# A change to a kernel

A Trainium2 kernel in raw Bass. Each change is traced through the code before it is run; then its result is given, and at the end why.

## The inputs

From the reference program:

~~~python
D_MODEL = 1024
BATCH = 1
SEQ = 512
DEPTH = 2
N_MIXERS = 2
N_RET_LAYERS = (DEPTH + 1) // 2
N_CONV_LAYERS = DEPTH // 2
RET_HEADS = 4
RET_DK = 256
RET_DV = 512
RET_QK = RET_HEADS * RET_DK
RET_V = RET_HEADS * RET_DV
RET_IN = 2 * RET_QK + 2 * RET_V
RET_CHUNK = 128
ROPE_BASE = 10000.0
CONV_WIDTH = 31
MOE_GROUPS = 4
MOE_EXPERTS_PER_GROUP = 8
MOE_EXPERTS = MOE_GROUPS * MOE_EXPERTS_PER_GROUP
MOE_TOPK = 2
MOE_FF = 512
MOE_BLOCK = 128
NORM_EPS = 1e-6
kernel_name = "hybrid_retention_conformer_hmoe"
_drawn_inputs = setup_inputs
def setup_inputs(seed: int = 0) -> dict:
    key = jax.random.key(seed)
    ks = iter(jax.random.split(key, 32))
    D = D_MODEL
    f32 = jnp.float32
    def nrm(shape, scale):
        return jax.random.normal(next(ks), shape, f32) * scale
    x = jax.random.normal(next(ks), (BATCH, SEQ, D), f32)
    offs = jax.random.randint(next(ks), (BATCH, 1), 0, 1024, dtype=jnp.int32)
    positions = (jnp.arange(SEQ, dtype=jnp.int32)[None, :] + offs).astype(jnp.int32)
    return {
        "x": x,
        "positions": positions,
        "norm_mix_g": 1.0 + nrm((DEPTH, D), 0.01),
        "norm_ffn_g": 1.0 + nrm((DEPTH, D), 0.01),
        "ret_w_in": nrm((N_RET_LAYERS, D, RET_IN), D ** -0.5),
        "ret_head_g": 1.0 + nrm((N_RET_LAYERS, RET_V), 0.01),
        "ret_w_out": nrm((N_RET_LAYERS, RET_V, D), RET_V ** -0.5),
        "conv_w_pw1": nrm((N_CONV_LAYERS, D, 2 * D), D ** -0.5),
        "conv_b_pw1": nrm((N_CONV_LAYERS, 2 * D), 0.01),
        "conv_w_dw": nrm((N_CONV_LAYERS, CONV_WIDTH, D), CONV_WIDTH ** -0.5),
        "conv_b_dw": nrm((N_CONV_LAYERS, D), 0.01),
        "conv_ln_g": 1.0 + nrm((N_CONV_LAYERS, D), 0.01),
        "conv_ln_b": nrm((N_CONV_LAYERS, D), 0.01),
        "conv_w_pw2": nrm((N_CONV_LAYERS, D, D), D ** -0.5),
        "conv_b_pw2": nrm((N_CONV_LAYERS, D), 0.01),
        "moe_w_rg": nrm((DEPTH, D, MOE_GROUPS), D ** -0.5),
        "moe_b_rg": nrm((DEPTH, MOE_GROUPS), 0.01),
        "moe_w_re": nrm((DEPTH, D, MOE_EXPERTS), D ** -0.5),
        "moe_b_re": nrm((DEPTH, MOE_EXPERTS), 0.01),
        "moe_w_gate": nrm((DEPTH, MOE_EXPERTS, D, MOE_FF), D ** -0.5),
        "moe_w_up": nrm((DEPTH, MOE_EXPERTS, D, MOE_FF), D ** -0.5),
        "moe_w_down": nrm((DEPTH, MOE_EXPERTS, MOE_FF, D), MOE_FF ** -0.5),
        "final_norm_g": 1.0 + nrm((D,), 0.01),
    }
def setup_inputs(seed=0):
    import zlib
    import numpy as np
    out = dict(_drawn_inputs(seed))
    spreads = {}
    factors = {'ret_head_g': 12.794,
     'conv_b_pw1': 3.908,
     'conv_b_dw': 3.539,
     'conv_ln_g': 33.315,
     'conv_ln_b': 32.31,
     'conv_b_pw2': 21.432,
     'moe_b_rg': 15.118,
     'final_norm_g': 32.057,
     'norm_ffn_g': 5.572,
     'moe_b_re': 4.593}
    for name, (base, spread) in spreads.items():
        noise = np.random.default_rng([zlib.crc32(name.encode()), seed]).standard_normal(out[name].shape)
        drawn = base * np.exp(spread * noise) if base else spread * noise
        out[name] = jnp.asarray(drawn.astype(out[name].dtype))
    for name, factor in factors.items():
        out[name] = (out[name] * factor).astype(out[name].dtype)
    return out
~~~

## The kernel

This version passes the check below. Parts that the changes do not touch are left out, as marked.

~~~python
from contextlib import ExitStack
import numpy as np
import concourse.bass as bass
from concourse import mybir
ALU = mybir.AluOpType
ACT = mybir.ActivationFunctionType
F32 = mybir.dt.float32
F32R = mybir.dt.float32r
I32 = mybir.dt.int32
U32 = mybir.dt.uint32
AX = mybir.AxisListType.X
P = 128
S = 512
D = 1024
NT = S // P
KT = D // P
HEADS, DK, DV = 4, 256, 512
QK, RV = HEADS * DK, HEADS * DV
WIDTH = 31
PAD = WIDTH - 1
# ... lines 21 to 25 left out
BLK = 32
QW = D // 4
GRP = 8
NBLK = 72
# ... lines 30 to 33 left out
NWT = 4
TILES = 8
C_ID, C_TRI, C_ONE, C_IOTA, C_MOD = 0, 128, 256, 384, 456
C_INV, C_QOFF, C_REV4, C_REV32, C_A = 584, 585, 586, 590, 622
C_EYE, NCONST = 630, 662
G_MIX, G_FFN, G_HEAD, B_PW1, B_DW, LN_G, LN_B, W_DW = 0, 16, 32, 48, 64, 72, 80, 88
NPAR = W_DW + KT * WIDTH
DEPTH = 3
# ... lines 42 to 49 left out
class Link:
    def __init__(self, eng, sem):
        self.eng, self.sem, self.n = eng, sem, 0
    def sent(self, ins):
        ins.then_inc(self.sem, 1)
        self.n = self.n + 1
    def wait(self):
        self.eng.wait_ge(self.sem, self.n)
# ... lines 58 to 60 left out
def program(nc, x_in, pos_in, const_in, decay_in, par_in, w_qk, w_v, w_g, w_out, w_pw1, w_pw2, b_pw2,
            w_router, b_router, w_gu0, w_gu1, w_down, g_final, out):
    with ExitStack() as ctx:
        def sb(name, shape, dt=F32):
            return ctx.enter_context(nc.sbuf_tensor(name, shape, dt))
        def sem(name):
            return ctx.enter_context(nc.semaphore(name))
        def sems(name, n):
            return [sem(f"{name}{i}") for i in range(n)]
        def next_tensor():
            return -(-nc.sbuf_base // 32) * 32
        ps = ctx.enter_context(nc.psum_tensor("ps", [P, 8, 512], F32))
        ring_at = next_tensor()
        ring = sb("ring", [P, NSLOT, SLOT])
        x = sb("x", [P, NT, D])
        hT_at = next_tensor()
        hT = sb("hT", [P, KT, S])
        area_a_at = next_tensor()
        area_a = sb("area_a", [P, 4096])
        area_b_at = next_tensor()
        area_b = sb("area_b", [P, KT * (S + PAD)])
        area_c_at = next_tensor()
        area_c = sb("area_c", [P, 6144])
        trig_at = next_tensor()
        trig = sb("trig", [P, 2, S])
        const = sb("const", [P, NCONST])
        par = sb("par", [P, NPAR])
        wr = sb("wr", [P, NL, KT, NG + NE])
        bias_2 = sb("bias_2", [P, D])
        bias_r = sb("bias_r", [P, NL, NG + NE])
        small = sb("small", [P, 64])
        counting = sb("counting", [P, 2, P], F32R)
        cum = sb("cum", [P, NE + 2], I32)
        idx = sb("idx", [P, NBLK], I32)
        idx_s = sb("idx_s", [P, GRP], I32)
        wts = sb("wts", [P, 2, NT])
        pos = sb("pos", [P, 2 * NT])
        both_hot = sb("both_hot", [P, 2 * NT, BLK])
        block_rows = sb("block_rows", [P, NT, BLK])
        hg = sb("hg", [P, QW])
# ... lines 101 to 106 stand in the diff
        hT_hi = over("hT_hi", [P, KT, S], hT_at, 0)
        w_hi = over("w_hi", [P, NWT, 512], ring_at, 4 * SLOT)
        w_lo = over("w_lo", [P, NWT, 512], ring_at, 4 * SLOT + NWT * 512)
        hT_lo = over("hT_lo", [P, KT, S], ring_at, 5 * SLOT)
        oT_hi = over("oT_hi", [P, NT, S], area_a_at, 2048)
        oT_lo = over("oT_lo", [P, NT, S], area_c_at, 2048)
# ... lines 113 to 117 left out
        ones = const[:, C_ONE:C_ONE + P]
        eps = small[:, 0:1]
        ss = small[:, 4:8]
        rt = small[:, 8:12]
        rstd = small[:, 12:16]
        group_exp = small[:, 48:64]
        expert_exp = small[:, 16:20]
        x_rstd, x_rstd2, x_eps, x_ss, x_rt = (small[:, n:n + 4] for n in range(20, 40, 4))
# ... lines 126 to 129 left out
        diag_more = trig[:, :, :].rearrange("p a (m i) -> p (a m) i", i=BLK)
        v = area_b[:, 0:2048].rearrange("p (j s) -> p j s", j=NT)
        sg = area_b[:, 2048:4096].rearrange("p (j s) -> p j s", j=NT)
        uT = area_b[:, :].rearrange("p (c s) -> p c s", c=KT)
        qT = area_c[:, 0:1024].rearrange("p (d s) -> p d s", d=2)
        kT = area_c[:, 1024:2048].rearrange("p (d s) -> p d s", d=2)
        tmp = area_c[:, 2048:4096].rearrange("p (d s) -> p d s", d=4)
        ang, turns, low, wrap = (tmp[:, n, :] for n in range(4))
        sin, cos = trig[:, 0, :], trig[:, 1, :]
        decay = area_c[:, 4096:6144].rearrange("p (h s) -> p h s", h=HEADS)
# ... lines 140 to 146 stand in the diff
                 hT[:, 0:4, :].rearrange("p k s -> p (k s)"), hT[:, 4:8, :].rearrange("p k s -> p (k s)")]
        room = area_c[:, route_at:route_at + GRP * QW]
        logitsT = area_c[0:NG + NE, route_at:route_at + S]
# ... lines 150 to 159 left out
        count, blocks, upto = room[:, 1832:1864].bitcast(I32), room[:, 1864:1896], room[:, 1896:1928]
        places = [ring[:, n, :] for n in range(NSLOT)] + \
            [area_c[:, 0:SLOT], area_b[:, 0:SLOT], hT[:, :, :].rearrange("p k s -> p (k s)")]
# ... lines 163 to 168 stand in the diff
        decay_loaded = sem("decay_loaded")
        par_loaded = sem("par_loaded")
        router_loaded = sem("router_loaded")
        pos_loaded = sem("pos_loaded")
        gfin_loaded = sem("gfin_loaded")
        y_loaded = [sems(f"y_loaded{l}_", NT) for l in range(NL)]
        out_stored = sem("out_stored")
        dve_link = sem("dve_link")
        act_link = sem("act_link")
        root_ready = sem("root_ready")
        x_root_ready, x_scale_ready = sem("x_root_ready"), sem("x_scale_ready")
        xn_ready = sem("xn_ready")
        hT_mm = sem("hT_mm")
        hT_even = sem("hT_even")
        hT_odd = sem("hT_odd")
        hi_ready, lo_ready, tile_used = sem("hi_ready"), sem("lo_ready"), sem("tile_used")
        hThi_ready, hTlo_ready, oTlo_ready = sem("hThi_ready"), sem("hTlo_ready"), sem("oTlo_ready")
        combined = sem("combined")
        trig_arg = sem("trig_arg")
        trig_ready = sem("trig_ready")
        sc_mm, pv_mm, tr_mm = (sem(n) for n in ("sc_mm", "pv_mm", "tr_mm"))
        rot_ready, sT_ready, on_ready, x_added = (
            sem(n) for n in ("rot_ready", "sT_ready", "on_ready", "x_added"))
# ... lines 192 to 202 stand in the diff
            return sems(name, NL)
        wts_ready, rstd_ready, logitT_ready, logitT_mm, logit_mm, exp_arg, exp_ready, onehot_ready, rank_mm, cum_ready, spread_ready, idx_mm, idx_ready = (
            both(n) for n in ("wts_ready", "rstd_ready", "logitT_ready", "logitT_mm", "logit_mm", "exp_arg", "exp_ready", "onehot_ready", "rank_mm", "cum_ready",
# ... lines 206 to 221 left out
        pw1_tiles = 4 * TILES
        def diagonal(c, n):
            return diag[:, c, n, :] if n < DIAGS else diag_more[:, (n - DIAGS) * KT + c, :]
        def tile_column(output, k):
            return (k % 4) * D + (k // 4) * 512 if output else k * 512
# ... lines 227 to 229 left out
        def _(sp):
# ... lines 231 to 237 left out
            sp.dma_start(area_b[:, 0:S].bitcast(I32), pos_in.partition_broadcast(P)).then_inc(pos_loaded, 16)
# ... lines 239 to 255 left out
            def first_experts(l, tiles):
                sources = [(w_gu0, 0), (w_gu1, 0), (w_down, 0), (w_gu0, 1), (w_gu1, 1), (w_down, 1)]
                for s, (w, e) in enumerate(sources):
                    if s < 4:
                        sp.wait_ge(lo_ready, tiles[s])
                    elif s == 4:
                        sp.wait_ge(tile_used, NWT + tiles[4])
                    load_slot(s, w[l, e])
            first_experts(0, [ret_tiles - n * TILES for n in (3, 2, 1, 0, 0)])
            for l in range(NL):
# ... lines 266 to 310 left out
                if l == 0:
                    for n in range(2):
                        sp.wait_ge(lo_ready, ret_tiles + (n + 1) * TILES)
                        load_slot(n, w_pw2[n])
# ... lines 315 to 320 stand in the diff
                    load_slot(6, w_gu0[1, 2])
                    load_slot(7, w_gu1[1, 2])
                    sp.wait_ge(lo_ready, split + TILES)
# ... lines 324 to 326 left out
                    sp.wait_ge(tile_used, NWT + split + 2 * TILES)
# ... lines 328 to 334 left out
        def _(pool):
# ... lines 336 to 339 left out
            with pool.Fori(0, HEADS) as h:
                for s in range(4):
                    for k in range(TILES):
                        split_lo(4 * TILES * h + (s * TILES + k), k % NWT, s, tile_column(s == 3, k))
            scatter_bound = pool.to_reg(8 * S - 1)
            for l in range(NL):
                def scatter(b):
                    pool.indirect_dma_start(
                        y_dram[l], bass.IndirectOffsetOnAxis(ap=idx_s[:, b:b + 1].bitcast(U32), axis=0),
                        y_out[:, b, :], None, bounds_check=scatter_bound, oob_is_err=False) \
# ... lines 350 to 362 stand in the diff
                total = pool.value_load(cum[0:1, NE:NE + 1], min_val=NE, max_val=NBLK - GRP)
                steps = pool.value_load(cum[0:1, NE + 1:NE + 2], min_val=NE // GRP - 1, max_val=NBLK // GRP - 2)
                with pool.Fori(0, steps) as g:
# ... lines 366 to 387 left out
        def _(act):
            link = Link(act, act_link)
            def norm_roots(n, x_ready):
                for i in range(NT):
                    x_ready(i)
                    link.done(nc.scalar.activation(xn[:, i, :], x[:, i, :], ACT.Square, accum_out=ss[:, i:i + 1]))
                    nc.scalar.activation(rt[:, i:i + 1], ss[:, i:i + 1], ACT.Sqrt, bias=eps,
                                         scale=1.0 / D).then_inc(root_ready, 1)
# ... lines 396 to 398 left out
            def norm_hi(n, m, gain):
                for k in range(KT):
                    act.wait_ge(hT_mm, KT * n + k + 1)
                    nc.scalar.activation(hT_hi[:, k, :], ps[:, k, :], ACT.Copy,
                                         scale=par[:, gain + k:gain + k + 1]).then_inc(hThi_ready, 1)
# ... lines 404 to 431 left out
            act.dma_start(par[:, :], par_in).then_inc(par_loaded, 16)
            act.wait_ge(par_loaded, 16)
            norm_hi(0, 0, G_MIX)
            for h in range(HEADS):
# ... lines 436 to 441 left out
                if h == 0:
                    for i in range(NT):
                        act.wait_ge(x_loaded[i], 16)
                        link.sent(nc.scalar.activation(xn[:, i, :], x[:, i, :], ACT.Square,
# ... lines 446 to 448 left out
                    nc.scalar.activation(x_rt, x_ss, ACT.Sqrt, bias=eps, scale=1.0 / D).then_inc(x_root_ready, 1)
                split(0, NWT, TILES)
# ... lines 451 to 456 left out
                split(2, 0, NWT)
                act.wait_ge(tile_used, 4 * TILES * h + (2 * TILES + NWT))
                if h == 0:
                    act.wait_ge(x_scale_ready, 1)
                for i in range(NT):
                    nc.scalar.activation(v[:, i, :], ps[:, B + i, :], ACT.Copy, scale=x_rstd2[:, i:i + 1]) \
                        .then_inc(v_ready, 1)
                split(2, NWT, TILES)
                act.wait_ge(slot_loaded[3], 16 * h + 16)
                split(3, 0, NWT)
                act.wait_ge(tile_used, 4 * TILES * h + (3 * TILES + NWT))
                for i in range(NT):
                    nc.scalar.activation(sg[:, i, :], ps[:, A + i, :], ACT.Silu, scale=x_rstd[:, i:i + 1]) \
                        .then_inc(sg_ready, 1)
                for i in range(NT):
                    act.wait_ge(pv_mm, 4 * h + (i + 1))
                    nc.scalar.activation(squares[:, i, :], ps[:, B + i, :], ACT.Square,
                                         accum_out=ss[:, i:i + 1]).then_inc(act_head, 1)
                    act.wait_ge(act_head, 4 * h + (i + 1))
                    nc.scalar.activation(rt[:, i:i + 1], ss[:, i:i + 1], ACT.Sqrt, bias=x_eps[:, i:i + 1],
                                         scale=1.0 / DV).then_inc(oroot_ready, 1)
                for f in range(NT):
                    act.wait_ge(tr_mm, 4 * h + (f + 1))
                    nc.scalar.activation(oT_hi[:, f, :], ps[:, A + f, :], ACT.Copy,
                                         scale=par[:, 4 * h + G_HEAD + f:4 * h + G_HEAD + f + 1]).then_inc(oT_ready, 1)
                split(3, NWT, TILES)
            turned_x(1)
# ... lines 484 to 489 stand in the diff
                for n in range(first, last):
                    if n % TILES == 0:
                        s = n // TILES % 4
                        act.wait_ge(slot_loaded[s], expert_base(1, s) - in_conv[s] + (16 if n < pw1_tiles else 32))
                    split_hi(ret_tiles + n, n % NWT, n // TILES % 4, tile_column(False, n % TILES))
            split_conv(0, TILES)
            for j in range(4):
                split_conv((j + 1) * TILES, (j + 1) * TILES + NWT)
                act.wait_ge(tile_used, ret_tiles + (j + 1) * TILES + NWT)
                for c in (2 * j, 2 * j + 1):
                    if c >= 2:
                        act.wait_ge(u_ready, c - 1)
                    nc.scalar.activation(sig[:, c % 2, :], ps[:, 4 * (j % 2) + 2 + c % 2, :], ACT.Sigmoid,
# ... lines 503 to 518 stand in the diff
                                     scale=par[:, LN_G + k:LN_G + k + 1]).then_inc(zh_ready, 1)
                act.wait_ge(zh_ready, k + 1)
                nc.scalar.copy(hT_hi[:, k, :], z[:, k, :]).then_inc(hThi_ready, 1)
            split_conv(pw1_tiles + NWT, pw1_tiles + 2 * TILES)
# ... lines 523 to 526 left out
            norm_roots(3, lambda i: act.wait_ge(combined, NT + i + 1))
        @block.tensor
        def _(pe):
# ... lines 530 to 536 left out
            def turn_x(added, count):
                for k in range(KT):
                    for i in range(NT):
                        if k == 0:
                            pe.wait_ge(added, count - NT)
                        elif k == KT // 2:
                            pe.wait_ge(added, count - NT + i + 1)
                        last = nc.tensor.transpose(ps[:, k, i * P:(i + 1) * P], x[:, i, k * P:(k + 1) * P], ident)
                    last.then_inc(hT_mm, 1)
            def stay_awake(bank, times):
                for _ in range(times):
                    nc.tensor.matmul(ps[:, bank, :], ident, const[:, 0:512], start=True, stop=True)
# ... lines 549 to 552 left out
            def product(number, bank, weights_stand, operand=None, begin=True, last=True, tiles=range(TILES),
                        split=None, turned=None, done=None):
                tokens = operand or (hT_hi, hT_lo)
                for k in tiles:
                    w = (w_hi[:, k % NWT, :], w_lo[:, k % NWT, :])
# ... lines 558 to 622 left out
            def one_block(l, t, turn, s_gu0, s_gu1, s_down):
# ... lines 624 to 626 left out
                for n, (s, done) in enumerate(((s_gu0, gu_half), (s_gu1, gu_mm))):
                    pe.wait_ge(slot_loaded[s], 16 * turn + (expert_base(l, s) + 16))
                    for k in range(KT // 2):
                        for g in range(4):
                            last = nc.tensor.matmul(ps[32 * g:32 * g + 32, 2, 0:256], hgT[:, n * (KT // 2) + k, :],
                                                    gate_up[n][:, k, :, g * P:(g + 1) * P],
                                                    start=(n == 0 and k == 0), stop=(n == 1 and k == KT // 2 - 1),
                                                    tile_position=(0, 32 * g))
# ... lines 635 to 647 left out
            def experts(l):
                with pe.Fori(0, LOOPED // DEPTH) as turn:
                    for n in range(DEPTH):
                        slots = slots_of[n]
                        first = pe.value_load(cum[0:1, bass.ds(DEPTH * turn + n, 1)], min_val=0, max_val=NBLK - 2)
# ... lines 653 to 655 left out
                for e in range(LOOPED, NE):
                    first = pe.value_load(cum[0:1, e:e + 1], min_val=0, max_val=NBLK - 2)
# ... lines 658 to 660 left out
            pe.sem_inc(tile_used, NWT)
# ... lines 662 to 670 left out
            stay_awake(0, 4)
            with pe.Fori(0, HEADS // 2) as pair:
                for odd in range(2):
# ... lines 674 to 682 left out
                    for j in range(NT):
                        pe.wait_ge(v_ready, 4 * h + (j + 1))
                        for d in range(2):
                            last = nc.tensor.matmul(ps[:, B + j, 0:S - j * P], kT[:, d, j * P:(j + 1) * P],
                                                    qT[:, d, j * P:S], start=(d == 0), stop=(d == 1))
# ... lines 688 to 704 left out
                    for n, at in enumerate((B, A)):
                        if n:
                            pe.wait_ge(oTlo_ready, 4 * h + 4)
                        product(tile(3), at, False, operand=(oT_hi, oT_lo), tiles=range(4 * n, 4 * n + 4),
                                turned=(4 * h if n == 0 else None))
# ... lines 710 to 715 stand in the diff
            stay_awake(0, 2)
            for j in range(4):
# ... lines 718 to 728 stand in the diff
                        for r in range(4):
                            rows, cols = square(r, c)
# ... lines 731 to 753 stand in the diff
            for n in range(2):
                product(lambda k: ret_tiles + pw1_tiles + n * TILES + k, 4 * n, False, split=(2 * KT, 0),
                        done=pw2_mm)
            turn_x(x2_added, 2 * NT)
            route(1)
            experts(1)
        @block.vector
        def _(dve):
            link = Link(dve, dve_link)
            V = nc.vector
            def scale_norm(n, tiles=range(NT)):
                for i in tiles:
                    dve.wait_ge(root_ready, 4 * (n - 1) + i + 1)
                    link.done(V.reciprocal(rstd[:, i:i + 1], rt[:, i:i + 1]))
                    if n < 4:
                        V.tensor_scalar(xn[:, i, :], x[:, i, :], rstd[:, i:i + 1], None, ALU.mult) \
                            .then_inc(xn_ready, 1)
                    else:
                        V.scalar_tensor_tensor(out=xn[:, i, :], in0=x[:, i, :], scalar=rstd[:, i:i + 1],
                                               in1=gfin[:, :], op0=ALU.mult, op1=ALU.mult).then_inc(xn_ready, 1)
# ... lines 774 to 780 left out
            def norm_lo(n, m, gain):
                for k in range(KT):
                    dve.wait_ge(hThi_ready, KT * m + k + 1)
                    V.scalar_tensor_tensor(out=hT_lo[:, k, :], in0=ps[:, k, :], scalar=par[:, gain + k:gain + k + 1],
                                           in1=hT_hi[:, k, :].bitcast(F32), op0=ALU.mult, op1=ALU.subtract) \
                        .then_inc(hTlo_ready, 1)
            def first_max(l, scores, best, rev, n, oh, ready=None):
                shape = [P, NT, n]
                link.done(V.tensor_tensor(eq[:, :, 0:n], scores, best.unsqueeze(2).to_broadcast(shape), ALU.is_equal))
                link.done(V.tensor_tensor(eq[:, :, 0:n], eq[:, :, 0:n], rev.unsqueeze(1).to_broadcast(shape), ALU.mult))
                link.done(V.tensor_reduce(pick[:, :], eq[:, :, 0:n], AX, ALU.max))
                ins = V.tensor_tensor(oh, eq[:, :, 0:n], pick[:, :].unsqueeze(2).to_broadcast(shape), ALU.is_equal)
                if ready is None:
                    link.done(ins)
                else:
                    ins.then_inc(ready, 1)
            def know_rows(l, t):
                first = isinstance(t, int) and t == 0
# ... lines 799 to 808 left out
                V.tensor_scalar(pos[:, :], pos[:, :], -float(BLK), None, ALU.add).then_inc(hot_step[l], 1)
            def turned_block(l, t, gain):
                dve.wait_ge(t1_mm[l], t + 1)
                for c in range(2):
                    ins = V.tensor_tensor(
# ... lines 814 to 823 left out
            def route(l, gain):
# ... lines 825 to 872 left out
                V.scalar_tensor_tensor(out=pos[:, :], in0=base[:, :], scalar=float(BLK), in1=rank[:, :],
                                       op0=ALU.mult, op1=ALU.add).then_inc(hot_step[l], 1)
# ... lines 875 to 898 left out
                V.tensor_scalar(idx[:, :], table, 4.0, const[:, C_QOFF:C_QOFF + 1],
                                ALU.mult, ALU.add).then_inc(idx_ready[l], 1)
# ... lines 901 to 906 left out
                V.tensor_tensor(wts[:, 1, :], wts[:, 0, :], expert_exp, ALU.mult).then_inc(wts_ready[l], 1)
            def expert_blocks(l, gain):
                total = dve.value_load(cum[0:1, NE:NE + 1], min_val=NE, max_val=NBLK - 1)
                with dve.Fori(0, total) as t:
                    dve.wait_ge(silu_ready[l], t + 1)
                    V.tensor_tensor(a_e[:, :], sg_e[:, :], ps[:, 2, P:2 * P], ALU.mult).then_inc(act_ready[l], 1)
# ... lines 913 to 916 left out
            def combine(l, n):
                dve.wait_ge(wts_ready[l], 1)
                for i in range(NT):
                    dve.wait_ge(y_loaded[l][i], 16)
                    for k in range(2):
                        ins = V.scalar_tensor_tensor(out=x[:, i, :], in0=ytile[i][:, k * D:(k + 1) * D],
# ... lines 923 to 926 left out
                    ins.then_inc(combined, 1)
# ... lines 928 to 930 left out
            V.memset(small[:, 0:4], EPS).then_inc(pad_zero, 1)
# ... lines 932 to 951 left out
            V.tensor_tensor(x_rstd2, x_rstd, x_rstd, ALU.mult).then_inc(x_scale_ready, 1)
# ... lines 953 to 960 left out
            with dve.Fori(0, HEADS // 2) as pair:
                for odd in range(2):
                    h, A, B = 2 * pair + odd, *banks_of[odd]
                    for n, dst in enumerate((qT, kT)):
                        lo, hi = ps[:, A + 2 * n, :], ps[:, A + 2 * n + 1, :]
                        if n == 0:
                            dve.wait_ge(tile_used, 4 * TILES * h + (TILES + NWT))
                        if n == 1:
                            dve.wait_ge(rot_ready, 4 * h + 2)
                        V.tensor_tensor(tmp[:, 0, :], lo, cos, ALU.mult)
                        V.tensor_tensor(tmp[:, 1, :], hi, sin, ALU.mult)
                        V.tensor_tensor(tmp[:, 2, :], lo, sin, ALU.mult)
                        V.tensor_tensor(tmp[:, 3, :], hi, cos, ALU.mult).then_inc(dve_head, 1)
                        dve.wait_ge(dve_head, 2 * h + (n + 1))
                        V.tensor_tensor(dst[:, 0, :], tmp[:, 0, :], tmp[:, 1, :], ALU.subtract).then_inc(rot_ready, 1)
                        V.tensor_tensor(dst[:, 1, :], tmp[:, 2, :], tmp[:, 3, :], ALU.add).then_inc(rot_ready, 1)
                    for j in range(NT):
                        dve.wait_ge(sc_mm, 4 * h + (j + 1))
                        V.tensor_tensor(sT[:, j, j * P:S], ps[:, B + j, 0:S - j * P],
                                        decay[:, bass.ds(h, 1), 0:S - j * P].rearrange("p a s -> p (a s)"),
                                        ALU.mult).then_inc(sT_ready, 1)
                    for i in range(NT):
# ... lines 983 to 986 left out
                        V.scalar_tensor_tensor(out=sg[:, i, :], in0=ps[:, B + i, :], scalar=rstd[:, i:i + 1],
                                               in1=sg[:, i, :], op0=ALU.mult, op1=ALU.mult).then_inc(on_ready, 1)
                    for f in range(NT):
                        dve.wait_ge(oT_ready, 4 * h + (f + 1))
                        V.scalar_tensor_tensor(out=oT_lo[:, f, :], in0=ps[:, A + f, :],
                                               scalar=par[:, bass.ds(4 * h + (G_HEAD + f), 1)],
                                               in1=oT_hi[:, f, :].bitcast(F32), op0=ALU.mult, op1=ALU.subtract) \
                            .then_inc(oTlo_ready, 1)
                    for m in range(8):
                        i, n = m % 4, m // 4
                        if i == 0:
                            dve.wait_ge(tile_used, 4 * TILES * h + (3 * TILES + 4 * (n + 1) + NWT))
                        V.tensor_tensor(x[:, i, n * 512:(n + 1) * 512], x[:, i, n * 512:(n + 1) * 512], ps[:, (A if n else B) + i, :],
                                        ALU.add).then_inc(x_added, 1)
# ... lines 1001 to 1003 left out
            route(0, G_FFN)
            expert_blocks(0, G_FFN)
            combine(0, 2)
# ... lines 1007 to 1012 stand in the diff
                    at = W_DW + c * WIDTH + HELD[c // 4] + n
                    many = min(DIAGS, WIDTH - HELD[c // 4] - n)
                    dst = diag_more[:, c::KT, :][:, 0:many, :] if n else diag[:, c, 0:many, :]
                    V.tensor_tensor(dst, const[:, C_EYE:C_EYE + BLK].unsqueeze(1).to_broadcast([P, many, BLK]),
                                    par[:, at:at + many].unsqueeze(2).to_broadcast([P, many, BLK]),
                                    ALU.mult).then_inc(diag_ready, 1)
            link.wait()
            def glu(j):
                for c in (2 * j, 2 * j + 1):
                    dve.wait_ge(sig_ready, c + 1)
                    V.scalar_tensor_tensor(out=uT[:, c, PAD:PAD + S], in0=ps[:, 4 * (j % 2) + c % 2, :],
                                           scalar=par[:, B_PW1 + c:B_PW1 + c + 1], in1=sig[:, c % 2, :],
                                           op0=ALU.add, op1=ALU.mult).then_inc(u_ready, 1)
            glu(0)
            taps = steps = 0
            for m in range(ROUNDS):
                for pair in range(2):
                    if m == 1:
                        dve.wait_ge(u_ready, 6 + 2 * pair)
                    last = [0, 0]
                    for k in range(HELD[m]):
                        for c in (2 * pair, 2 * pair + 1):
# ... lines 1035 to 1037 left out
                            if steps in (1, 1 + 2 * HELD[0]):
                                dve.wait_ge(u_ready, 2 + 2 * pair)
                            at = W_DW + (4 * m + c) * WIDTH + k
                            if k == 0:
                                ins = V.tensor_scalar(held[m][:, c, :], uT[:, 4 * m + c, 0:S], par[:, at:at + 1], None,
                                                      ALU.mult)
                            else:
                                dve.wait_ge(dve_conv, last[c % 2])
                                ins = V.scalar_tensor_tensor(out=held[m][:, c, :], in0=uT[:, 4 * m + c, k:k + S],
                                                             scalar=par[:, at:at + 1], in1=held[m][:, c, :],
                                                             op0=ALU.mult, op1=ALU.add)
                            if k == HELD[m] - 1:
                                ins.then_inc(held_ready, 1)
                            else:
                                ins.then_inc(dve_conv, 1)
                                taps = taps + 1
                                last[c % 2] = taps
# ... lines 1055 to 1070 stand in the diff
            for k in range(KT):
                dve.wait_ge(hThi_ready, 2 * KT + k + 1)
                V.tensor_tensor(hT_lo[:, k, :], z[:, k, :], hT_hi[:, k, :].bitcast(F32), ALU.subtract) \
# ... lines 1074 to 1076 left out
            for n in range(2):
                for i in range(NT):
                    if i < 3:
                        dve.wait_ge(pw2_mm, 3 * n + i + 1)
                    else:
                        dve.wait_ge(tile_used, NWT + ret_tiles + pw1_tiles + (n + 1) * TILES)
                    V.tensor_tensor(x[:, i, n * 512:(n + 1) * 512], x[:, i, n * 512:(n + 1) * 512],
                                    ps[:, 4 * n + i, :], ALU.add).then_inc(x2_added, 1)
# ... lines 1085 to 1092 left out
def shape_constants():
# ... lines 1094 to 1099 left out
    c[:, C_MOD:C_MOD + P] = p % BLK
    c[:, C_INV] = np.float32(10000.0) ** (-np.arange(P, dtype=np.float32) / np.float32(P))
    c[:, C_QOFF] = p // BLK - 4
    c[:, C_EYE:C_EYE + BLK] = p[:, None] % BLK == np.arange(BLK)[None, :]
# ... lines 1104 to 1113 left out
def kernel(**inputs):
# ... lines 1115 to 1123 left out
    par = np.concatenate([columns(a["norm_mix_g"]), columns(a["norm_ffn_g"]), columns(a["ret_head_g"]),
# ... lines 1125 to 1130 left out
    def tiled(w):
        rows, cols = w.shape[2:]
# ... lines 1133 to 1156 left out
~~~

## The check

Each version is built for the chip and then run in the instruction-level simulator with its race detector on. The run must end, and the outputs must be finite and agree with the reference within bounds. A version can fail by a data race, a semaphore race, a deadlock, NaN or inf, wrong values, a read of memory that it has not written, or a refusal by the build. The simulator fills memory that was never written with NaN and refuses most reads of bytes that still belong to an earlier tile.

## Change 1, to the kernel above

~~~diff
--- before.py
+++ after.py
@@ -101,6 +101,7 @@
         hgT = sb("hgT", [P, KT, BLK])
         sg_e = sb("sg_e", [P, P])
         a_e = sb("a_e", [P, P])
+        bias_dw = sb("bias_dw", [P, KT])
         aT_e = sb("aT_e", [P, P])
         def over(name, shape, under, words):
             return nc.alloc_sbuf_tensor_at(name, shape, F32R, offset=under + 4 * words)
@@ -140,7 +141,9 @@
         z = area_c[:, 0:4096].rearrange("p (c s) -> p c s", c=KT)
         sig = area_c[:, 4096:5120].rearrange("p (b s) -> p b s", b=2)
         ln_root, ln_scale = sig[:, 0, :], sig[:, 1, :]
-        z_sum = area_c[:, 5120:5632]
+        tap_sums = sig[:, 0, 0:P]
+        means, square_sums = area_c[:, 5120:5632], area_c[:, 5632:6144]
+        bias_mean = small[:, 40:41]
         held = [z[:, 4:8, :], ring[:, 2, 0:2048].rearrange("p (c s) -> p c s", c=4)]
         z_squares = area_a[:, :].rearrange("p (c s) -> p c s", c=KT)
         ytile = [area_a[:, 0:2048], area_a[:, 2048:4096],
@@ -163,6 +166,9 @@
         gfin = trig[:, :, :].rearrange("p a s -> p (a s)")
         y_out = area_c[:, 4096:4096 + GRP * QW].rearrange("p (b c) -> p b c", b=GRP)
         y_dram = [nc.dram_tensor(f"y_dram{l}", [8 * S, QW], F32, kind="Internal").ap() for l in range(NL)]
+        tap_dram = nc.dram_tensor("tap_dram", [WIDTH * (PAD + S + 1)], F32, kind="Internal").ap()
+        tap_rows = tap_dram[0:WIDTH * (PAD + S)].rearrange("(k t) -> k t", t=PAD + S)
+        tap_slanted = tap_dram.rearrange("(k t) -> k t", t=PAD + S + 1)[:, 0:S]
         slot_loaded = sems("slot_loaded", 3 * DEPTH)
         x_loaded = sems("x_loaded", NT)
         const_loaded = sem("const_loaded")
@@ -192,11 +198,11 @@
         v_ready, sg_ready, oroot_ready, oT_ready = (
             sem(n) for n in ("v_ready", "sg_ready", "oroot_ready", "oT_ready"))
         act_head, dve_head, dve_norm = sem("act_head"), sem("dve_head"), sem("dve_norm")
-        diag_ready, held_ready, conv_mm, zv_ready, z_summed = (
-            sem(n) for n in ("diag_ready", "held_ready", "conv_mm", "zv_ready", "z_summed"))
-        sig_ready, u_ready, z_ready, mean_mm, centred, squared, var_mm, lnroot_ready, zn_ready, \
+        diag_ready, held_ready, conv_mm, zv_ready, bias_mm, bias_ready, tap_mm, taps_summed, taps_stored, taps_loaded, square_mm, squares_ready, squared_v = (
+            sem(n) for n in ("diag_ready", "held_ready", "conv_mm", "zv_ready", "bias_mm", "bias_ready", "tap_mm", "taps_summed", "taps_stored", "taps_loaded", "square_mm", "squares_ready", "squared_v"))
+        sig_ready, u_ready, z_ready, squared, var_mm, lnroot_ready, zn_ready, \
             zh_ready, pw2_mm, x2_added, pad_zero, dve_conv = (
-                sem(n) for n in ("sig_ready", "u_ready", "z_ready", "mean_mm", "centred", "squared", "var_mm",
+                sem(n) for n in ("sig_ready", "u_ready", "z_ready", "squared", "var_mm",
                                  "lnroot_ready", "zn_ready", "zh_ready", "pw2_mm", "x2_added", "pad_zero",
                                  "dve_conv"))
         def both(name):
@@ -315,6 +321,14 @@
                     split = ret_tiles + pw1_tiles
                     sp.wait_ge(lo_ready, split)
                     load_slot(3, w_gu0[1, 1])
+                    sp.wait_ge(taps_summed, 1)
+                    sp.dma_start(tap_rows[:, 0:PAD], uT[0:WIDTH, 0, 0:PAD]).then_inc(taps_stored, 16)
+                    for q in range(4):
+                        sp.dma_start(tap_rows[:, PAD + q * P:PAD + (q + 1) * P],
+                                     tap_sums[BLK * q:BLK * q + WIDTH, :]).then_inc(taps_stored, 16)
+                    sp.wait_ge(taps_stored, 16 * 5)
+                    for r in range(4):
+                        sp.dma_start(means[BLK * r:BLK * r + WIDTH, :], tap_slanted).then_inc(taps_loaded, 16)
                     sp.wait_ge(conv_mm, ROUNDS)
                     load_slot(2, w_down[1, 0])
                     sp.wait_ge(hTlo_ready, 3 * KT)
@@ -350,13 +364,6 @@
                         .then_inc((scattered_lo if b < GRP // 2 else scattered_hi)[l], 16)
                 if l == 1:
                     for n in range(pw1_tiles + 2 * TILES):
-                        if n == pw1_tiles + NWT:
-                            pool.wait_ge(z_ready, 2)
-                            nc.gpsimd.tensor_tensor(z_sum, z[:, 0, :], z[:, 1, :], ALU.add).then_inc(z_summed, 1)
-                            for c in (2, 3):
-                                pool.wait_ge(z_ready, c + 1)
-                                pool.wait_ge(z_summed, c - 1)
-                                nc.gpsimd.tensor_tensor(z_sum, z_sum, z[:, c, :], ALU.add).then_inc(z_summed, 1)
                         split_lo(ret_tiles + n, n % NWT, n // TILES % 4, tile_column(False, n % TILES))
                 pool.wait_ge(idx_ready[l], 1)
                 pool.sem_inc(y_free[l], GRP)
@@ -484,6 +491,8 @@
             norm_roots(0, lambda i: act.wait_ge(x_added, 8 * HEADS + 8))
             expert_norm(0)
             expert_blocks(0)
+            act.wait_ge(bias_mm, 1)
+            nc.scalar.activation(bias_mean, ps[:, 0, 0:1], ACT.Copy, scale=-1.0 / D).then_inc(bias_ready, 1)
             norm_roots(1, lambda i: act.wait_ge(combined, i + 1))
             norm_hi(2, 1, G_MIX + KT)
             def split_conv(first, last):
@@ -503,16 +512,23 @@
                                          bias=par[:, B_PW1 + KT + c:B_PW1 + KT + c + 1]).then_inc(sig_ready, 1)
                 if j < 3:
                     split_conv((j + 1) * TILES + NWT, (j + 2) * TILES)
-            for first, n in ((0, 4), (4, 2)):
-                act.wait_ge(conv_mm, first // 4 + 1)
-                for c in range(first, first + n):
-                    nc.scalar.activation(z[:, c, :], ps[:, c, :], ACT.Identity,
-                                         bias=par[:, B_DW + c:B_DW + c + 1]).then_inc(z_ready, 1)
-            for c in range(KT):
-                act.wait_ge(centred, c + 1)
+            act.wait_ge(tap_mm, 1)
+            nc.scalar.activation(tap_sums, ps[:, 4, 0:P], ACT.Copy, scale=-1.0 / D).then_inc(taps_summed, 1)
+            act.wait_ge(conv_mm, 1)
+            for c in range(4):
+                nc.scalar.activation(z[:, c, :], ps[:, c, :], ACT.Identity,
+                                     bias=bias_dw[:, c:c + 1]).then_inc(z_ready, 1)
+            for c in range(4):
+                act.wait_ge(z_ready, c + 1)
                 nc.scalar.activation(z_squares[:, c, :], z[:, c, :], ACT.Square).then_inc(squared, 1)
+            act.wait_ge(square_mm, 1)
+            nc.scalar.activation(square_sums, ps[:, 0, :], ACT.Copy, scale=1.0 / BLK).then_inc(squares_ready, 1)
+            act.wait_ge(conv_mm, 2)
+            for c in (4, 5, 6):
+                nc.scalar.activation(z_squares[:, c, :], ps[:, c, :], ACT.Square,
+                                     bias=bias_dw[:, c:c + 1]).then_inc(squared, 1)
             act.wait_ge(var_mm, 1)
-            nc.scalar.activation(ln_root, ps[:, 3, :], ACT.Sqrt, bias=eps, scale=1.0 / D).then_inc(lnroot_ready, 1)
+            nc.scalar.activation(ln_root, ps[:, 1, :], ACT.Sqrt, bias=eps, scale=1.0 / D).then_inc(lnroot_ready, 1)
             for k in range(KT):
                 act.wait_ge(zn_ready, k + 1)
                 nc.scalar.activation(z[:, k, :], z[:, k, :], ACT.Silu, bias=par[:, LN_B + k:LN_B + k + 1],
@@ -710,6 +726,12 @@
             turn_x(x_added, 8 * HEADS + 8)
             route(0)
             experts(0)
+            pe.wait_ge(combined, 1)
+            for c in range(KT):
+                last = nc.tensor.matmul(ps[:, 0, 0:1], ones, par[:, B_DW + c:B_DW + c + 1], start=(c == 0),
+                                        stop=(c == KT - 1))
+            last.then_inc(bias_mm, 1)
+            pe.wait_ge(bias_ready, 1)
             turn_norm(2)
             pe.wait_ge(hThi_ready, KT + 1)
             pe.wait_ge(hTlo_ready, KT + 1)
@@ -718,11 +740,39 @@
                 if j >= 2:
                     pe.wait_ge(u_ready, 2 * j - 2)
                 product(lambda k: ret_tiles + j * TILES + k, 4 * (j % 2), True, split=(KT, 4))
+            def sum_taps():
+                for c in range(KT):
+                    for q in range(4):
+                        last = nc.tensor.matmul(ps[BLK * q:BLK * q + WIDTH, 4, 0:P],
+                                                par[:, W_DW + c * WIDTH:W_DW + (c + 1) * WIDTH],
+                                                uT[:, c, PAD + q * P:PAD + (q + 1) * P],
+                                                start=(c == 0), stop=(c == KT - 1), tile_position=(0, BLK * q))
+                last.then_inc(tap_mm, 1)
+            def subtract_mean(m, stop):
+                pe.wait_ge(taps_loaded, 16 * 4)
+                for r in range(4):
+                    rows = slice(BLK * r, BLK * r + WIDTH)
+                    last = nc.tensor.matmul(ps[:, 4 * m + r, :], ones[rows, :], means[rows, :], start=False,
+                                            stop=stop, tile_position=(BLK * r, 0))
+                return last
             def square(r, c):
                 return slice(32 * r, 32 * r + 32), slice(32 * c, 32 * c + 32)
             for m in range(ROUNDS):
                 pe.wait_ge(u_ready, (6, 8)[m])
                 for n in range(WIDTH - HELD[m]):
+                    if m == 0 and n == 8:
+                        pe.wait_ge(u_ready, KT)
+                        sum_taps()
+                    if m == 1 and n == 0:
+                        pe.wait_ge(taps_summed, 1)
+                    if m == 1 and n == 4:
+                        subtract_mean(0, True).then_inc(conv_mm, 1)
+                    if m == 1 and n == 13:
+                        pe.wait_ge(squared, 4)
+                        for c in range(4):
+                            last = nc.tensor.matmul(ps[BLK * c:BLK * c + BLK, 0, :], ones[:, 0:BLK], z_squares[:, c, :],
+                                                    start=True, stop=True, tile_position=(0, BLK * c))
+                        last.then_inc(square_mm, 1)
                     if n == 0 or n == DIAGS:
                         pe.wait_ge(diag_ready, KT if n == 0 else KT + 4)
                     for c in range(4):
@@ -731,23 +781,21 @@
                             nc.tensor.matmul(ps[cols, 4 * m + r, :], diagonal(4 * m + c, n)[rows, :],
                                              uT[rows, 4 * m + c, HELD[m] + n:HELD[m] + n + S],
                                              start=(n == 0), stop=False, tile_position=(32 * r, 32 * c))
+                if m == 1:
+                    subtract_mean(1, False)
+                    pe.wait_ge(squares_ready, 1)
+                    nc.tensor.matmul(ps[:, 1, :], ones, square_sums, start=True, stop=False)
                 pe.wait_ge(held_ready, 4 * m + 4)
                 for c in range(4):
                     for r in range(4):
                         rows, cols = square(r, c)
                         last = nc.tensor.matmul(ps[cols, 4 * m + r, :], const[rows, C_EYE:C_EYE + BLK],
-                                                held[m][rows, c, :], start=False, stop=True,
+                                                held[m][rows, c, :], start=False, stop=(m == 1),
                                                 tile_position=(32 * r, 32 * c))
-                last.then_inc(conv_mm, 1)
-            parts = ((z_sum, z_summed, 3), (z[:, 4, :], z_ready, 5), (z[:, 6, :], zv_ready, 1),
-                     (z[:, 5, :], z_ready, 6), (z[:, 7, :], zv_ready, 2))
-            for n, (part, ready, count) in enumerate(parts):
+            last.then_inc(conv_mm, 1)
+            for c, ready, count in ((4, squared, 5), (7, squared_v, 1), (5, squared, 6), (6, squared, 7)):
                 pe.wait_ge(ready, count)
-                last = nc.tensor.matmul(ps[:, 2, :], ones, part, start=(n == 0), stop=(n == len(parts) - 1))
-            last.then_inc(mean_mm, 1)
-            for c in range(KT):
-                pe.wait_ge(squared, c + 1)
-                last = nc.tensor.matmul(ps[:, 3, :], ones, z_squares[:, c, :], start=(c == 0), stop=(c == KT - 1))
+                last = nc.tensor.matmul(ps[:, 1, :], ones, z_squares[:, c, :], start=False, stop=(c == 6))
             last.then_inc(var_mm, 1)
             pe.wait_ge(u_ready, KT)
             stay_awake(4, 5)
@@ -1007,6 +1055,8 @@
             norm_lo(2, 1, G_MIX + KT)
             for i in range(NT):
                 link.sent(V.tensor_tensor(x[:, i, :], x[:, i, :], bias_2[:, :], ALU.add))
+            dve.wait_ge(bias_ready, 1)
+            link.sent(V.tensor_scalar(bias_dw[:, :], par[:, B_DW:B_DW + KT], bias_mean, None, ALU.add))
             link.sent(V.memset(uT[:, :, 0:PAD], 0.0))
             for n, lot in ((0, range(KT)), (DIAGS, range(4, KT))):
                 for c in lot:
@@ -1055,16 +1105,16 @@
                 if m == 0:
                     glu(3)
             dve.wait_ge(conv_mm, ROUNDS)
-            for c in (6, 7):
-                V.tensor_scalar(z[:, c, :], ps[:, c, :], par[:, B_DW + c:B_DW + c + 1], None, ALU.add) \
-                    .then_inc(zv_ready, 1)
-            dve.wait_ge(mean_mm, 1)
-            for c in range(KT):
-                V.scalar_tensor_tensor(out=z[:, c, :], in0=ps[:, 2, :], scalar=-1.0 / D, in1=z[:, c, :],
-                                       op0=ALU.mult, op1=ALU.add).then_inc(centred, 1)
+            for c in (7, 4, 5, 6):
+                V.tensor_scalar(z[:, c, :], ps[:, c, :], bias_dw[:, c:c + 1], None, ALU.add).then_inc(zv_ready, 1)
+                if c == 7:
+                    dve.wait_ge(zv_ready, 1)
+                    V.tensor_tensor(z_squares[:, c, :], z[:, c, :], z[:, c, :], ALU.mult).then_inc(squared_v, 1)
             dve.wait_ge(lnroot_ready, 1)
             link.done(V.reciprocal(ln_scale, ln_root))
+            dve.wait_ge(zv_ready, 4)
             def scale_z(k):
+                dve.wait_ge(z_ready, min(k + 1, 4))
                 V.tensor_tensor(z[:, k, :], z[:, k, :], ln_scale, ALU.mult).then_inc(zn_ready, 1)
             scale_z(0)
             scale_z(1)
~~~

### Trace

1. Hunks in order.
 - Allocations: `bias_dw` [128, 8] is new, 32 bytes per partition.
 - Views: `z_sum` goes. `tap_sums` = sig words 0:128, `means` = area_c 5120:5632, the `square_sums` view = area_c 5632:6144, `bias_mean` = small 40:41.
 - DRAM: `tap_dram` of 31*543 words, with two views.
 - Semaphores: `mean_mm`, `centred`, `z_summed` go; nine tap, bias and square names arrive.
 - SP: five stores and four loads of the tap sums.
 - Pool: the three `z_sum` adds go.
 - ACT: `bias_mean`, `tap_sums`, z 0..3 with `bias_dw`, squares of 0..3, `square_sums`, squares of 4..6 from PSUM, root from bank 1.
 - PE: bias sum in bank 0, `sum_taps` in bank 4, `subtract_mean`, `square_mm` in bank 0, variance in bank 1.
 - DVE: `bias_dw`, z in the order 7, 4, 5, 6, the square of 7, and `scale_z` waits.

2. Is the bias chain able to start? DVE's `combine` sends `combined` 1, PE passes `pe.wait_ge(combined, 1)`, and eight matmuls sum all B_DW columns into bank 0, column 0. ACT reads it after `bias_mm` 1 and scales by -1/1024. PE holds at `bias_ready` 1 before `turn_norm(2)` rewrites banks. The root that ACT delays needs `combined` 1 too, so no cycle appears. DVE waits `bias_ready` before `bias_dw`, and the later `link.wait()` precedes `glu(0)`, so every ACT reader behind `tap_mm` (which follows `u_ready` 8) sees it. Whether a left-out line uses small column 40 is not visible; the printed slices are 0:1, 4:40 and 48:64.

3. Does `sum_taps` hold the right numbers? At m=0, n=8 PE waits `u_ready` 8, so `glu(3)` has read banks 4 and 5 and sig. For c=0 each q starts its own quadrant (31 rows at 32q), and for c=7 all stop. Column tiles of one bank with the same rows of the array do not conflict. Row k of quadrant q is the tap-k sum over 1024 channels for tokens 128q..128q+127. ACT's copy reads 128 rows; rows 31, 63, 95, 127 are older pw1 results, finite, and never stored.

4. Does the slant index correctly? `tap_rows[k, j]` is word 542k+j; `tap_slanted[k, t]` is 543k+t = 542k+(t+k). For k=0, t=0 it is word 0, a pad zero. For k=15, t=100, it is row 15, column 115. For k=30, t=511 it is 16290+511 = 16801, the last of 16802 words. Columns 0:30 come from the zeroed pad, and the four 128-wide stores fill 30:542. SP waits `taps_stored` 80, five full counts, before loading. Only the full total is waited for, and `taps_loaded` 64 likewise, so partial counts cannot mislead.

5. Are the reused SBUF words free? `tap_sums` overwrites sig buffer 0 after `tap_mm`, hence after `u_ready` 8, so the Sigmoid of c=6 has been consumed. `ln_root` rewrites it after `var_mm`, which follows `taps_loaded` and so `taps_stored`. `means` and `square_sums` lie in the layer-0 `y_out` span, whose scatters precede `combined`. The printed lines do not place `diag`, so overlap with `z_squares` cannot be read off; still, squares 0..3 follow `conv_mm` 1, after the last diagonal of c<4, and squares 4..7 follow `conv_mm` 2.

6. Round boundary: does PE deadlock? At m=1, n=0 it waits `taps_summed` 1; ACT reaches that after its j loop and `tap_mm` 1, which PE's own `sum_taps` raises earlier, at m=0. At n=4 it waits 64 from SP, which was behind `lo_ready` split, pw1 tiles already used. `subtract_mean(0, True)` then raises `conv_mm` to 1. ACT writes z 0..3, squares them, and PE at n=13 passes `squared` 4. `square_sums` follows `square_mm`, and PE waits `squares_ready` before bank 1. No link waits on a later one.

7. Are row tiles mixed in a bank? The Trainium skill's PSUM page says different row tiles may not access one bank together. `subtract_mean` puts row tile r into bank 4m+r, the same pairing as the diagonal matmuls. Bank 4's full-height tap matmuls are fenced by `taps_summed`. Bank 0's square matmuls follow `squared` 4, which implies the subtraction completed and ACT had read banks 0..3.

8. Arithmetic of the variance: `square_mm` gives each quadrant 32 equal rows of one chunk's column sums; after 1/32, `ones` times all 128 rows yields the sum over four chunks. Then chunks 4, 7, 5, 6 add with start=False and stop on c=6. The mean enters as -1/1024 of the taps plus the centred bias, so z is already centred. Values are consistent.

9. Waits that left with the removed blocks: PE formerly waited `z_ready` 5 and 6 and `zv_ready` 1 and 2, that is, for every PSUM read of banks 4..7. It now waits `squared` 5, 6, 7 and `squared_v` 1 only. Who reads banks 4..7? ACT's Square reads 4, 5, 6 and raises `squared`. DVE reads 7, then, after the square of 7, reads 4, 5, 6 through `V.tensor_scalar(z[:, c, :], ps[:, c, :], ...)`, raising `zv_ready` to 2, 3, 4. Does any PE line wait on those?

10. In the printed lines PE has no `zv_ready` wait any more. After `last.then_inc(var_mm, 1)` come `pe.wait_ge(u_ready, KT)`, satisfied since round 0, and `stay_awake(4, 5)`: five matmuls writing all 512 columns of bank 4. DVE's read of bank 4 is issued after the increment of `squared_v` that PE waits for, so `squared_v` 1 does not cover it. `squared` 5..7 come from ACT, whose Squares wait only `conv_mm` 2. `dve.wait_ge(zv_ready, 4)` binds DVE itself, not PE. Nothing therefore orders PE's write of bank 4 against DVE's read of `ps[:, 4, :]`; a late read would even take `ident` times constants for z chunk 4.

11. A second exposure stands beside it: ACT's Square of c=4..6 and DVE's add of the same banks both follow `conv_mm` 2 with no order between them. The PSUM page counts two engines reading one bank and quadrant at once as a collision. Formerly ACT had 4 and 5 and DVE had 6 and 7, disjoint.

12. Remaining: `scale_z` waits `z_ready` up to 4 and follows `zv_ready` 4; its write of z follows the Squares through `lnroot_ready`. `load_slot(2)` after `conv_mm` 2 is fenced because the held matmuls carry that last increment.

13. Weighing: tap, bias and variance paths close, and no cycle or illegal operand appears in the printed lines. The fault rests on bank 4, where the dropped `zv_ready` and `z_ready` waits leave PE's filler matmuls unordered with DVE's read, with the unordered ACT and DVE reads of banks 4..6 beside it. The race detector is expected to report a data race there.

Verdict before the run: it fails with a data race (chance of passing: 7 in 100).

### Result

The version failed with a data race.

~~~text
PsumBankConflict: PSUM bank conflict (core 0): DVE READ(ps) and the earlier Activation READ(ps) both use PSUM bank 4, partitions 0-31, and nothing orders them: the earlier instruction is Activation instruction #451 and engine DVE is only synchronized with Activation instructions through #450.
Prior Instruction I-1637 : ACT Activation wait:S[conv_mm]>=2 out=[dt.float32@area_a_set+2048:[[4096, 128], [1, 512]]] in=[dt.float32@ps_set+2048:[[4096, 128], [1, 512]], dt.float32@bias_dw_set+4:[[8, 128], [1, 1]], 1, 0] func=ActivationFunctionType.Square  update:S[squared]++1
Current Instruction I-6635 : DVE TensorScalarPtr out=[dt.float32@area_c_set+2048:[[6144, 128], [1, 512]]] in=[dt.float32@ps_set+2048:[[4096, 128], [1, 512]], dt.float32@bias_dw_set+4:[[8, 128], [1, 1]]] op0=AluOpType.add reverse0=False op1=AluOpType.bypass reverse1=False apply_transpose=False is_tensor_scalar_addr=False is_scalar_tensor_tensor=False is_tensor_tensor_scan=False negate_second_output=False  update:S[zv_ready]++1
~~~

## Trying a fix

Step 11 found it: I-1637 is ACT's Square for c=4 and I-6635 DVE's add for c=4, both at ps+2048, bank 4; DVE knows ACT only through #450, before #451. Per-bank `squared` waits order them. Step 10's filler write is mended with `zv_ready` 4.

~~~diff
--- before.py
+++ after.py
@@ -798,4 +798,5 @@
                 last = nc.tensor.matmul(ps[:, 1, :], ones, z_squares[:, c, :], start=False, stop=(c == 6))
             last.then_inc(var_mm, 1)
+            pe.wait_ge(zv_ready, 4)
             pe.wait_ge(u_ready, KT)
             stay_awake(4, 5)
@@ -1107,4 +1108,6 @@
             dve.wait_ge(conv_mm, ROUNDS)
             for c in (7, 4, 5, 6):
+                if c != 7:
+                    dve.wait_ge(squared, c + 1)
                 V.tensor_scalar(z[:, c, :], ps[:, c, :], bias_dw[:, c:c + 1], None, ALU.add).then_inc(zv_ready, 1)
                 if c == 7:
~~~

ACT raises `squared` to 5, 6 and 7 for banks 4, 5 and 6, so each DVE read follows the matching Square. DVE reaches `zv_ready` 4 without needing `var_mm`, so PE's new wait closes no cycle and its filler follows every read. The new semaphore counts are small. The remaining risk is a later fault hidden by this one, perhaps in the tap path, the accumulation groups or left-out lines. Chance of passing: 85 in 100.

The patched version passed the check.

The run confirms that the version with both waits passes in the simulator; it was not run on a chip. The `squared` waits cure the reported pair and give up the overlap of the two engines' reads per bank. The message never named the filler, and no run tested its wait alone; bank 4 needs only `zv_ready` 2. Making ACT's Squares wait on `zv_ready` would order the pair too.

## Why change 1 failed

The rule is the Trainium skill's, on its PSUM page: two engines on one bank and quadrant collide, reads against reads included. Before the change ACT read banks 4 and 5 and DVE read 6 and 7, so no order between them was needed.

On a chip the PSUM page measures ScalarE-read against VectorE-read as `PSUM_COLLISION`, with wrong data. Harm needs the reads to overlap in time; not run.

The trace in hindsight. Steps 9 to 11 decided it, but step 13 ranked the faults the other way from the report. It rests the case on "PE's filler matmuls unordered with DVE's read", and puts the pair that the run reported "beside it". Step 10's exposure also stands in the failing code, though no message names it. The patched version closes it by a wait in PE.

Recounted and sound: word 16801 of 16802 in step 4, 80 and 64 for the tap transfers.

The patched version settles step 6's deadlock question for the simulator. Step 5's claim that the scatters precede `combined` rests on left-out lines, and where `diag` lies is left out too, as step 5 says. Step 2's list of printed `small` slices is short: `V.memset(small[:, 0:4], EPS)` is printed as well, which does not touch column 40.

To carry over. When a change makes a second engine read a PSUM bank that formerly had one reader, check that a semaphore orders the two reads, since read against read on one bank and quadrant counts. When waits on evacuation are dropped, check each later write to those banks, filler matmuls included.
